# Transformer block: attention and retention heads, gated merge, convolutional feed-forward, norms

A Trainium2 kernel in Tile, and a series of changes to it. Each change is traced through the code, then its result is given.

The kernel streams all weights as `[P, 2 * CW]` halves: `load` brings them into four `raw` buffers, and `part` splits each into `whi` and `wlo` with the scalar and vector engines. The main loop walks the groups of `plan()`; each turn of `slot` takes two halves and, except in the last turn but one, whose halves are held for the last, queues matmuls that accumulate into an `acc` tile of two PSUM banks, two such tiles rotating. Post-processing runs as generators: `closed` spawns one or two tasks per finished group (the last group goes to `finish` instead), `run_tasks` advances each by one stage per turn, and the tasks' own matmuls and transposes collect in `between`, which `issue` weaves into `stream` on the tensor engine. Dependencies between engines are tracked by Tile, and a tile's slot is reused only after the last access, read or write, to its former holder. SBUF pools are opened and closed on the left and right side as the phases change, and the `att` banks give way to `acc2` in the feed-forward phase.

## The inputs

The reference program's inputs, by name, type and shape:

~~~text
x: float32 [1, 256, 2048]
attn_norm_w: float32 [1, 2048]
w_in: float32 [1, 2048, 11264]
ret_norm_w: float32 [1, 1024]
w_ret_up: float32 [1, 1024, 2048]
w_moba_up: float32 [1, 1024, 2048]
w_out: float32 [1, 2048, 2048]
ffn_norm_w: float32 [1, 2048]
w_ffn_up: float32 [1, 2048, 11264]
conv_w: float32 [1, 3, 11264]
conv_b: float32 [1, 11264]
w_ffn_down: float32 [1, 5632, 2048]
final_norm_w: float32 [2048]
~~~

## The kernel

This version passes the check below.

~~~python
from contextlib import ExitStack
import numpy as np
import concourse.bass as bass
import concourse.tile as tile
from concourse import mybir
from concourse._compat import with_exitstack
F32 = mybir.dt.float32
F32R = mybir.dt.float32r
BF16 = mybir.dt.bfloat16
AF = mybir.ActivationFunctionType
OP = mybir.AluOpType
AX = mybir.AxisListType
PSUM = bass.MemoryType.PSUM
P = 128
S = 256
NT = S // P
D = 2048
KD = D // P
RH, RD = 4, 256
MH, MD = 8, 128
DFF = 5632
NFB = DFF // P
CW = 512
EPS = 1e-6
MASKED = -1e30
V_ATTN, V_RET, V_FFN, V_CONV = 0, 16, 24, 40
NVEC = V_CONV + 4 * 2 * NFB
RAW_BUFS, PART_BUFS = 4, 4
def pieces_in():
    rw, mw = RH * RD, MH * MD
    rq, rk, rv, rg = 0, rw, 2 * rw, 3 * rw
    mq = 4 * rw
    mk, mv = mq + mw, mq + 2 * mw
    gr = mq + 3 * mw
    gm = gr + D
    out = []
    for hg in range(2):
        out.append(("mv", hg, [(mv + CW * hg, CW)]))
        for hp in range(2):
            h = 4 * hg + 2 * hp
            out.append(("mqk", h, [(b + MD * x, MD) for x in (h, h + 1) for b in (mk, mq)]))
    for hg in range(2):
        out.append(("rv", hg, [(rv + CW * hg, CW)]))
        out.append(("rg", hg, [(rg + CW * hg, CW)]))
        for h in (2 * hg, 2 * hg + 1):
            out.append(("rqk", h, [(rk + RD * h, RD), (rq + RD * h, RD)]))
    gates = [(("gr", c, [(gr + CW * c, CW)]), ("gm", c, [(gm + CW * c, CW)])) for c in range(D // CW)]
    return out, gates
def plan():
    first, gates = pieces_in()
    groups = [(k, n, "w_in", cols, D) for k, n, cols in first]
    for c in range(D // CW):
        for k, n, cols in gates[c]:
            groups.append((k, n, "w_in", cols, D))
        groups.append(("um", c, "w_moba_up", [(CW * c, CW)], MH * MD))
        groups.append(("ur", c, "w_ret_up", [(CW * c, CW)], RH * RD))
    for c in range(D // CW):
        groups.append(("wo", c, "w_out", [(CW * c, CW)], D))
    for f in range(0, NFB, 2):
        cols = [(b + P * x, P) for x in (f, f + 1) for b in (0, DFF)]
        groups.append(("up", f, "w_ffn_up", cols, D))
    for c in range(D // CW):
        groups.append(("dn", c, "w_ffn_down", [(CW * c, CW)], DFF))
    return groups
@with_exitstack
def block(ctx: ExitStack, tc: tile.TileContext, a):
    nc = tc.nc
    groups = plan()
    sb = ctx.enter_context(tc.tile_pool(name="sb", bufs=1))
    wp = ctx.enter_context(tc.tile_pool(name="wp", bufs=1))
    ps = ctx.enter_context(tc.tile_pool(name="ps", bufs=1, space=PSUM))
    banks = ExitStack()
    spare = {"att": banks.enter_context(tc.tile_pool(name="psa", bufs=1, space=PSUM))}
    px = ctx.enter_context(tc.tile_pool(name="px", bufs=1))
    left, right = ExitStack(), ExitStack()
    ctx.enter_context(tc.manual_schedule())
    def pool(stack, name, side="left"):
        return stack.enter_context(tc.tile_pool(name=name, bufs=1, side=side))
    def f32(ap):
        return ap.bitcast(F32)
    raws, parts = {}, {}
    wts = a["wts"]
    n_halves = wts.shape[0]
    def spans(n):
        step = CW if n < 2 else 2 * CW
        return [slice(c, c + step) for c in range(0, 2 * CW, step)]
    def load(n, *some):
        if n < n_halves:
            if n not in raws:
                raws[n] = wp.tile([P, 2 * CW], F32, name="raw", bufs=RAW_BUFS)
            for w in some or spans(n):
                nc.sync.dma_start(raws[n][:, w], wts[n, :, w])
    def part(n, *some):
        if n < n_halves:
            if n not in parts:
                parts[n] = [wp.tile([P, 2 * CW], F32R, name=x, bufs=PART_BUFS) for x in ("whi", "wlo")]
            for w in some or spans(n):
                split2(parts[n][0][:, w], parts[n][1][:, w], raws[n][:, w])
            if not some or some[0] == spans(n)[-1]:
                raws.pop(n)
                load(n + RAW_BUFS)
    def split2(hi, lo, full, scale=None):
        if scale is None:
            nc.scalar.activation(hi, full, AF.Copy)
            nc.vector.tensor_sub(lo, full, f32(hi))
        else:
            nc.scalar.activation(hi, full, AF.Copy, scale=scale)
            nc.vector.scalar_tensor_tensor(lo, full, scale, f32(hi), op0=OP.mult, op1=OP.subtract)
    stream, between = [], []
    def mm(out, a, b, to=between, **kw):
        to.append(lambda: nc.tensor.matmul(out, a, b, **kw))
    def mm3(out, ah, al, bh, bl, start, stop, **kw):
        mm(out, ah, bh, start=start, stop=False, **kw)
        mm(out, ah, bl, start=False, stop=False, **kw)
        mm(out, al, bh, start=False, stop=stop, **kw)
    def flip(out, full):
        between.append(lambda: nc.tensor.transpose(out, full, ident))
    def issue():
        n, m = len(stream), len(between)
        first, done = n // 3, 0
        for i, one_mm in enumerate(stream):
            one_mm()
            while done < m and done * (n - first) < (i + 1 - first) * m:
                between[done]()
                done += 1
        assert done == m
        stream.clear()
        between.clear()
    def att(name):
        return spare["att"].tile([P, 512], F32, name=name, tag="att", bufs=4)
    def second_pair():
        if "up" not in spare:
            banks.close()
            spare.pop("att")
            spare["up"] = banks.enter_context(tc.tile_pool(name="psu", bufs=1, space=PSUM))
        return spare["up"].tile([P, 2, 512], F32, name="acc2", bufs=2)
    def pair(ap):
        return ap.rearrange("p (a t) -> p a t", a=2)
    def twice(ap):
        return ap[:, None, :].to_broadcast([ap.shape[0], 2, ap.shape[1]])
    def rsqrt(name, ss, n):
        nt = ss.shape[1]
        ms = sb.tile([P, nt], F32, name=name + "ms", bufs=2)
        nc.vector.tensor_scalar(ms, ss, 1.0 / n, EPS, op0=OP.mult, op1=OP.add)
        r = sb.tile([P, nt], F32, name=name, bufs=2)
        nc.gpsimd.tensor_tensor(r, ms, mhalf[:, :nt], op=OP.pow)
        return r
    def across(r):
        t = att("across")
        for j in range(NT):
            mm(t[:, j * P:(j + 1) * P], r[:, j:j + 1].to_broadcast([P, P]), ident, start=True, stop=True)
        return t[:, :S]
    tasks = []
    def spawn(task, *args, after=0):
        def stages():
            for _ in range(after):
                yield
            rest = task(*args)
            if rest is not None:
                yield from rest
        tasks.append(stages())
    def run_tasks():
        for g in list(tasks):
            try:
                next(g)
            except StopIteration:
                tasks.remove(g)
    vec = sb.tile([P, NVEC], F32, name="vec")
    nc.scalar.dma_start(vec[:, :V_RET], a["vec"][:, :V_RET])
    ident = sb.tile([P, P], F32, name="ident")
    one = sb.tile([P, 1], F32, name="one")
    nc.gpsimd.memset(one, 1.0)
    mhalf = sb.tile([P, NT], F32, name="mhalf")
    nc.gpsimd.memset(mhalf, -0.5)
    xb = px.tile([P, KD, 2, S], F32R, name="xb")
    xh, xl = xb[:, :, 0, :], xb[:, :, 1, :]
    ot = {k: px.tile([P, 8, S], F32R, name="ot" + k) for k in ("rh", "rl", "mh", "ml")}
    orows = a["out"].rearrange("(t p) d -> p t d", p=P)
    xrows = a["x"].rearrange("(t p) d -> p t d", p=P)
    p0 = pool(right, "p0", "right")
    p1 = pool(left, "p1")
    k1 = {}
    big = {}
    xts = {}
    def load_x(k):
        xts[k] = p0.tile([P, 2, S], F32, name="xt", bufs=RAW_BUFS)
        if k:
            nc.sync.dma_start(xts[k], a["xT"][:, k:k + 2, :])
            load(k // 2) if k < 2 * RAW_BUFS else None
        else:
            for j in range(2):
                nc.sync.dma_start(xts[0][:, j, :], a["xT"][:, j, :])
                load(0, spans(0)[j])
    def part_x(k):
        if k < KD:
            for j in range(2):
                split2(xh[:, k + j, :], xl[:, k + j, :], xts[k][:, j, :], vec[:, V_ATTN + k + j:V_ATTN + k + j + 1])
                if k == 0:
                    part(0, spans(0)[j])
        k -= 2
        if 0 <= k < KD:
            t = xts.pop(k)
            if k == 0:
                k1["sq"] = p0.tile([P, 2, S], F32, name="sq")
                nc.scalar.activation(k1["sq"], t, AF.Square)
            else:
                sq = p1.tile([P, 2, S], F32, name="sqk", tag="full", bufs=2)
                nc.scalar.activation(sq, t, AF.Square)
                nc.gpsimd.tensor_add(k1["sq"], k1["sq"], sq)
            if k + 2 * RAW_BUFS < KD:
                load_x(k + 2 * RAW_BUFS)
    def setup():
        yield
        cst = {}
        nc.sync.dma_start(ident, a["ident"])
        for name, p in (("mask", P), ("rcos", P), ("rsin", P), ("mcos", P), ("msin", 32)):
            cst[name] = p0.tile([p, a[name].shape[1]], F32, name=name)
            nc.sync.dma_start(cst[name], a[name])
        k1["decay"] = p1.tile([P, RH, S], F32, name="decay")
        nc.sync.dma_start(k1["decay"], a["decay"])
        nc.sync.dma_start(vec[:, V_RET:], a["vec"][:, V_RET:])
        yield
        yield
        yield
        for name, src in (("one", ident), ("mask", cst["mask"])):
            k1[name] = p1.tile([P, P], BF16, name=name + "b")
            nc.scalar.activation(k1[name], src, AF.Copy)
        ss = att("ss")
        for t in range(NT):
            for i in range(2):
                mm(ss[:, t:t + 1], k1["sq"][:, i, t * P:(t + 1) * P], one, start=i == 0, stop=i == 1)
        yield
        k1["r1"] = rsqrt("r1", ss[:, :NT], D)
        yield
        b = across(k1["r1"])
        yield
        for name, p in (("rcos", P), ("mcos", P), ("msin", 32)):
            k1[name] = p1.tile([p, S], F32, name=name + "r")
            nc.vector.tensor_mul(k1[name], cst[name], b[:p])
        k1["rsin"] = p1.tile([P, 2, S], F32, name="rsinr")
        nc.vector.scalar_tensor_tensor(k1["rsin"][:, 0, :], cst["rsin"], -1.0, b, op0=OP.mult, op1=OP.mult)
        nc.vector.tensor_mul(k1["rsin"][:, 1, :], cst["rsin"], b)
    def keep_v(acc, vh, vl):
        for t in range(NT):
            split2(vh[:, t, :], vl[:, t, :], acc[:, t, :], k1["r1"][:, t:t + 1])
    def keep_silu(acc, out):
        for t in range(NT):
            r = k1["r1"][:, t:t + 1]
            sig = p1.tile([P, CW], F32, name="sig", tag="tmp", bufs=2)
            nc.scalar.activation(sig, acc[:, t, :], AF.Sigmoid, scale=r)
            nc.vector.scalar_tensor_tensor(out[:, t, :], acc[:, t, :], r, sig, op0=OP.mult, op1=OP.mult)
    swap16 = [(i + 16) % 32 for i in range(32)]
    def moba(acc, h, vh, vl):
        hv = slice((h % 4) * MD, (h % 4 + 1) * MD)
        full = p1.tile([P, 2, S], F32, name="mfull", tag="full", bufs=2)
        nc.vector.tensor_mul(full, pair(acc), twice(k1["mcos"]))
        sw = p1.tile([32, 2, S], F32, name="sw", tag="tmp", bufs=2)
        nc.vector.stream_shuffle(sw, pair(acc[:32]), swap16)
        nc.gpsimd.tensor_mul(sw, sw, twice(k1["msin"]))
        nc.gpsimd.tensor_add(full[:32], full[:32], sw)
        yield
        kh = p1.tile([P, 2, S], F32R, name="mh", tag="kqh", bufs=4)
        kl = p1.tile([P, 2, S], F32R, name="ml", tag="kql", bufs=4)
        split2(kh, kl, full)
        yield
        s = att("s")
        mm3(s[:, :P], kh[:, 1, :P], kl[:, 1, :P], kh[:, 0, :P], kl[:, 0, :P], True, False)
        mm(s[:, :P], k1["one"], k1["mask"], start=False, stop=True)
        mm3(s[:, P:384], kh[:, 1, P:], kl[:, 1, P:], kh[:, 0, :], kl[:, 0, :], True, False)
        mm(s[:, S:384], k1["one"], k1["mask"], start=False, stop=True)
        yield
        st = p1.tile([P, 3, 2], F32, name="st", bufs=2)
        pe = p1.tile([P, 384], F32, name="pe", bufs=2)
        rows = (slice(0, P), slice(P, 384))
        for t, w in enumerate(rows):
            nc.vector.tensor_reduce(st[:, 0, t:t + 1], s[:, w], axis=AX.X, op=OP.max, negate=True)
        nc.vector.tensor_scalar_mul(st[:, 1, :], st[:, 0, :], MD ** -0.5)
        yield
        for t, w in enumerate(rows):
            nc.scalar.activation(pe[:, w], s[:, w], AF.Exp, scale=MD ** -0.5, bias=st[:, 1, t:t + 1],
                                 accum_out=st[:, 2, t:t + 1])
        ri = p1.tile([P, 2], F32, name="ri", bufs=2)
        nc.vector.reciprocal(ri, st[:, 2, :])
        for t, w in enumerate(rows):
            nc.vector.tensor_scalar_mul(pe[:, w], pe[:, w], ri[:, t:t + 1])
        yield
        pt = att("pt")
        for b in range(3):
            w = slice(b * P, (b + 1) * P)
            flip(pt[:, w], pe[:, w])
        yield
        th = p1.tile([P, 384], F32R, name="th", bufs=2)
        tl = p1.tile([P, 384], F32R, name="tl", bufs=2)
        split2(th, tl, pt[:, :384])
        yield
        o = att("o")
        mm3(o[:, :S], vh[:, 0, hv], vl[:, 0, hv], th[:, :S], tl[:, :S], True, False)
        mm3(o[:, P:S], vh[:, 1, hv], vl[:, 1, hv], th[:, S:], tl[:, S:], False, True)
        yield
        split2(ot["mh"][:, h, :], ot["ml"][:, h, :], o[:, :S])
    def retention(acc, h, vh, vl, gate):
        hv = slice((h % 2) * RD, (h % 2 + 1) * RD)
        fulls, hs, ls = [], [], []
        for x in range(2):
            full = p1.tile([P, 2, S], F32, name="rfull", tag="full", bufs=2)
            b = p1.tile([P, 2, S], F32, name="rb", tag="tmp", bufs=2)
            nc.vector.tensor_mul(full, pair(acc[:, x, :]), twice(k1["rcos"]))
            for i in range(2):
                nc.vector.tensor_mul(b[:, i, :], pair(acc[:, x, :])[:, 1 - i, :], k1["rsin"][:, i, :])
            nc.gpsimd.tensor_add(full, full, b)
            fulls.append(full)
        yield
        for full in fulls:
            hs.append(p1.tile([P, 2, S], F32R, name="rh", tag="kqh", bufs=4))
            ls.append(p1.tile([P, 2, S], F32R, name="rl", tag="kql", bufs=4))
            split2(hs[-1], ls[-1], full)
        yield
        s = att("rs")
        for i in range(2):
            mm3(s[:, :S], hs[0][:, i, :P], ls[0][:, i, :P], hs[1][:, i, :], ls[1][:, i, :], i == 0, i == 1)
        for i in range(2):
            mm3(s[:, S:384], hs[0][:, i, P:], ls[0][:, i, P:], hs[1][:, i, P:], ls[1][:, i, P:], i == 0, i == 1)
        yield
        full = p1.tile([P, 384], F32, name="sd", tag="pe", bufs=2)
        nc.vector.tensor_mul(full[:, :S], s[:, :S], k1["decay"][:, h, :])
        nc.vector.tensor_mul(full[:, S:], s[:, S:384], k1["decay"][:, h, :P])
        yield
        th = p1.tile([P, 384], F32R, name="rth", tag="th", bufs=2)
        tl = p1.tile([P, 384], F32R, name="rtl", tag="tl", bufs=2)
        split2(th, tl, full)
        yield
        o = att("ro")
        mm3(o[:, :RD], th[:, :P], tl[:, :P], vh[:, 0, hv], vl[:, 0, hv], True, True)
        mm3(o[:, RD:], th[:, P:S], tl[:, P:S], vh[:, 0, hv], vl[:, 0, hv], True, False)
        mm3(o[:, RD:], th[:, S:], tl[:, S:], vh[:, 1, hv], vl[:, 1, hv], False, True)
        yield
        ss = p1.tile([P, NT], F32, name="rss", bufs=2)
        on = p1.tile([P, NT, RD], F32, name="on", bufs=1)
        for t in range(NT):
            nc.scalar.activation(on[:, t, :], o[:, t * RD:(t + 1) * RD], AF.Square, accum_out=ss[:, t:t + 1])
        r = rsqrt("rr", ss, RD)
        yield
        for t in range(NT):
            nc.vector.scalar_tensor_tensor(on[:, t, :], o[:, t * RD:(t + 1) * RD], r[:, t:t + 1], gate[:, t, hv],
                                           op0=OP.mult, op1=OP.mult)
        yield
        tr = att("tr")
        for i in range(2):
            for t in range(NT):
                w = slice(i * P, (i + 1) * P)
                flip(tr[:, i * S + t * P:i * S + (t + 1) * P], on[:, t, w])
        yield
        for i in range(2):
            k = 2 * h + i
            split2(ot["rh"][:, k, :], ot["rl"][:, k, :], tr[:, i * S:(i + 1) * S], vec[:, V_RET + k:V_RET + k + 1])
    def flipped(full, dsth, dstl, k0, weight):
        trs = []
        for b in range(2):
            tr = att("ftr")
            for i in range(2):
                w = slice((2 * b + i) * P, (2 * b + i + 1) * P)
                for t in range(NT):
                    flip(tr[:, i * S + t * P:i * S + (t + 1) * P], full[:, t, w])
            trs.append(tr)
        yield
        for b in range(2):
            k = k0 + 2 * b
            if weight is None:
                split2(dsth[:, k:k + 2, :], dstl[:, k:k + 2, :], pair(trs[b]))
            else:
                for i in range(2):
                    split2(dsth[:, k + i, :], dstl[:, k + i, :], trs[b][:, i * S:(i + 1) * S],
                           vec[:, weight + k + i:weight + k + i + 1])
    def keep_sig(acc, out):
        for t in range(NT):
            nc.scalar.activation(out[:, t, :], acc[:, t, :], AF.Sigmoid, scale=k1["r1"][:, t:t + 1])
    def gate_moba(acc, sig):
        nc.vector.tensor_mul(sig, acc, sig)
    def merge(acc, sigr, sigm, c):
        nc.vector.tensor_mul(sigr, acc, sigr)
        nc.vector.tensor_add(sigr, sigr, sigm)
        yield
        yield from flipped(sigr, big["mh"], big["ml"], 4 * c, None)
    def residual(acc, xp, c):
        x2 = big["x2"][:, :, c * CW:(c + 1) * CW]
        nc.vector.tensor_add(x2, acc, xp)
        yield
        for t in range(NT):
            nc.scalar.activation(acc[:, t, :], x2[:, t, :], AF.Square, accum_out=big["ss2"][:, t, c:c + 1])
        yield from flipped(x2, xh, xl, 4 * c, V_FFN)
    def second_norm():
        ss = sb.tile([P, NT], F32, name="ss2t")
        nc.vector.reduce_sum(ss, big["ss2"], axis=AX.X)
        r = rsqrt("r2", ss, D)
        yield
        b = across(r)
        yield
        big["r2b"] = sb.tile([P, S], F32, name="r2b")
        nc.vector.tensor_copy(big["r2b"], b)
    def ffn_slot(f):
        if f < 8:
            return ot["rh"][:, f, :], ot["rl"][:, f, :]
        if f < 16:
            return ot["mh"][:, f - 8, :], ot["ml"][:, f - 8, :]
        return big["gh"][:, f - 16, :], big["gl"][:, f - 16, :]
    def ffn(acc, f):
        pf = big["pf"]
        u = big["u"][f % 2]
        y = pf.tile([P, 2, S], F32, name="y", bufs=2)
        if len(acc.shape) == 2:
            full = pair(acc)
        else:
            full = y
            nc.scalar.activation(y, acc[:, :, S:], AF.Copy)
            nc.vector.tensor_add(y, acc[:, :, :S], y)
        nc.vector.tensor_mul(u[:, :, 2:], full, twice(big["r2b"]))
        yield
        cv = [vec[:, V_CONV + 4 * (f + j * NFB):V_CONV + 4 * (f + j * NFB) + 4] for j in range(2)]
        for j in range(2):
            nc.scalar.activation(y[:, j, :], u[:, j, 0:S], AF.Identity, scale=cv[j][:, 0:1], bias=cv[j][:, 3:4])
        for i in (1, 2):
            for j in range(2):
                nc.vector.scalar_tensor_tensor(y[:, j, :], u[:, j, i:i + S], cv[j][:, i:i + 1], y[:, j, :],
                                               op0=OP.mult, op1=OP.add)
        yield
        g = pf.tile([P, S], F32, name="g", bufs=2)
        nc.scalar.activation(g, y[:, 0, :], AF.Silu)
        nc.vector.tensor_mul(g, g, y[:, 1, :])
        yield
        split2(*ffn_slot(f), g)
    def last(acc, c):
        w = slice(c * CW, (c + 1) * CW)
        x3 = big["x2"][:, :, w]
        nc.vector.tensor_add(x3, acc, x3)
        yield
        for t in range(NT):
            nc.scalar.activation(acc[:, t, :], x3[:, t, :], AF.Square, accum_out=big["ss3"][:, t, c:c + 1])
        nc.vector.tensor_mul(x3, x3, big["wf"][:, None, w].to_broadcast([P, NT, CW]))
    def finish(acc, t):
        c = D // CW - 1
        w = slice(c * CW, (c + 1) * CW)
        x3 = big["x2"][:, t, :]
        ss = sb.tile([P, 1], F32, name="ss3t", bufs=2)
        nc.vector.tensor_add(x3[:, w], acc, x3[:, w])
        nc.scalar.activation(acc, x3[:, w], AF.Square, accum_out=big["ss3"][:, t, c:c + 1])
        nc.vector.reduce_sum(ss, big["ss3"][:, t, :], axis=AX.X)
        r = rsqrt("r3", ss, D)
        nc.vector.tensor_mul(x3[:, w], x3[:, w], big["wf"][:, w])
        for c in range(D // CW):
            w = slice(c * CW, (c + 1) * CW)
            if c % 2:
                nc.scalar.activation(x3[:, w], x3[:, w], AF.Copy, scale=r)
                nc.scalar.dma_start(orows[:, t, w], x3[:, w])
            else:
                nc.vector.tensor_scalar_mul(x3[:, w], x3[:, w], r)
                nc.sync.dma_start(orows[:, t, w], x3[:, w])
    now = {}
    def opened(kind, n):
        if kind in ("mv", "rv"):
            now["v"] = [p1.tile([P, NT, CW], F32R, name="v" + x, bufs=2) for x in "hl"]
        elif kind == "rg":
            now["g"] = p1.tile([P, NT, CW], F32, name="gate", bufs=1)
        elif kind == "gr":
            if n == 0:
                right.close()
                big["pg"] = pool(right, "pg", "right")
            now["sr"] = big["pg"].tile([P, NT, CW], F32, name="sr", bufs=2)
        elif kind == "gm":
            now["sm"] = big["pg"].tile([P, NT, CW], F32, name="sm", bufs=1)
        elif kind == "um":
            return ot["mh"], ot["ml"]
        elif kind == "ur":
            if n == 0:
                assert len(tasks) <= 1, len(tasks)
                left.close()
                big["pm"] = pool(left, "pm")
                big["mh"], big["ml"] = (big["pm"].tile([P, KD, S], F32R, name="mg" + x) for x in "hl")
            return ot["rh"], ot["rl"]
        elif kind == "dn" and n == 0:
            big["wf"] = big["pf"].tile([P, D], F32, name="wf")
            nc.sync.dma_start(big["wf"], a["wf"][None, :].to_broadcast([P, D]))
        elif kind == "wo":
            now["xp"] = big["pm"].tile([P, NT, CW], F32, name="xp", bufs=2)
            nc.sync.dma_start(now["xp"], xrows[:, :, n * CW:(n + 1) * CW])
            return big["mh"], big["ml"]
        return xh, xl
    def closed(kind, n, acc, more):
        if kind in ("mv", "rv"):
            spawn(keep_v, acc, *now["v"], after=2 if slot == 4 else 0)
        elif kind == "rg":
            spawn(keep_silu, acc, now["g"])
        elif kind == "mqk":
            spawn(moba, acc[:, 0, :], n, *now["v"])
            spawn(moba, acc[:, 1, :], n + 1, *now["v"], after=2)
        elif kind == "rqk":
            spawn(retention, acc, n, *now["v"], now["g"])
        elif kind == "gr":
            spawn(keep_sig, acc, now["sr"])
        elif kind == "gm":
            spawn(keep_sig, acc, now["sm"])
        elif kind == "um":
            spawn(gate_moba, acc, now["sm"])
        elif kind == "ur":
            spawn(merge, acc, now["sr"], now["sm"], n)
        elif kind == "wo":
            if n == 0:
                assert not tasks, len(tasks)
                right.close()
                pr = pool(right, "pr", "right")
                big["x2"] = pr.tile([P, NT, D], F32, name="x2")
                for k in ("ss2", "ss3"):
                    big[k] = sb.tile([P, NT, 4], F32, name=k)
            spawn(residual, acc, now["xp"], n)
            if n == D // CW - 1:
                spawn(second_norm, after=1)
        elif kind == "up":
            if n == 0:
                assert not tasks, len(tasks)
                left.close()
                pf = big["pf"] = pool(left, "pf")
                big["gh"], big["gl"] = (pf.tile([P, NFB - 16, S], F32R, name="g" + x) for x in "hl")
                big["u"] = [pf.tile([P, 2, S + 2], F32, name=f"u{i}") for i in range(2)]
                for u in big["u"]:
                    nc.vector.memset(u[:, :, 0:2], 0.0)
            pairs = [acc[:, 0, :], acc[:, 1, :]] if more is None else [acc, more]
            spawn(ffn, pairs[0], n)
            spawn(ffn, pairs[1], n + 1, after=2)
        elif kind == "dn" and n < D // CW - 1:
            spawn(last, acc, n)
    idle = p1.tile([P, 2, S], F32, name="idle", tag="tmp", bufs=2)
    nc.vector.memset(idle[:, 0, :], 0.0)
    t = att("idle")
    for _ in range(5):
        nc.tensor.matmul(t[:, :S], idle[:, 0, :P], idle[:, 0, :], start=True, stop=True)
    for n in range(RAW_BUFS):
        load_x(2 * n)
    part_x(0)
    part_x(2)
    part(1)
    spawn(setup)
    def products(kind, act, accs, kc, halves, tokens, nk):
        for h, (hi, lo) in enumerate(halves):
            for j in range(2):
                kt = 4 * kc + 2 * h + j
                begin, end = kt == 0, kt == nk - 1
                xs = ffn_slot(kt) if kind == "dn" else [x[:, kt, :] for x in act]
                if len(accs) == 4:
                    for b in range(4):
                        w = slice(j * CW + b * P, j * CW + (b + 1) * P)
                        mm(accs[b], hi[:, w], xb[:, kt, :, :], start=begin, stop=False, to=stream)
                        mm(accs[b][:, :S], lo[:, w], xs[0], start=False, stop=end, to=stream)
                elif kind in ("mqk", "rqk", "up"):
                    for b in range(4):
                        w = slice(j * CW + b * P, j * CW + (b + 1) * P)
                        mm3(accs[b // 2][:, (b % 2) * S:(b % 2 + 1) * S], hi[:, w], lo[:, w], *xs,
                            begin and b % 2 == 0, end, skip_group_check=True, to=stream)
                else:
                    w = slice(j * CW, (j + 1) * CW)
                    for t in tokens:
                        tok = slice(t * P, (t + 1) * P)
                        mm3(accs[t], xs[0][:, tok], xs[1][:, tok], hi[:, w], lo[:, w], begin, end, to=stream)
    n_slots = n_halves // 2
    slot = 0
    for kind, n, _, _, rows in groups:
        nk = rows // P
        act = opened(kind, n)
        acc = ps.tile([P, 2, 512], F32, name="acc", bufs=2)
        accs = [acc[:, t, :] for t in range(NT)]
        more = None
        if kind == "up" and n >= 2:
            more = second_pair()
            accs += [more[:, t, :] for t in range(NT)]
        if (kind, n) == groups[-1][:2]:
            accs[1] = second_pair()[:, 0, :]
        for kc in range(nk // 4):
            for h in range(2):
                part_x(4 * slot + 4 + 2 * h)
                part(2 * slot + 2 + h)
            run_tasks()
            halves = [parts.pop(2 * slot + h) for h in range(2)]
            if slot < n_slots - 2:
                products(kind, act, accs, kc, halves, range(NT), nk)
                issue()
            elif slot == n_slots - 2:
                held = halves
            else:
                for t in range(NT):
                    products(kind, act, accs, kc - 1, held, [t], nk)
                    products(kind, act, accs, kc, halves, [t], nk)
                    issue()
                    finish(accs[t], t)
            slot += 1
        closed(kind, n, acc, more)
    assert not tasks and not between
    right.close()
    left.close()
    banks.close()
def stream(inputs):
    out = []
    for _, _, name, cols, rows in plan():
        w = inputs[name].reshape(rows, -1)
        w = np.concatenate([w[:, c:c + n] for c, n in cols], axis=1)
        out.append(w.reshape(rows // 256, 2, P, CW).transpose(0, 2, 1, 3).reshape(-1, P, 2 * CW))
    return np.concatenate(out, axis=0)
def constants():
    f = np.float32
    pos = np.arange(S, dtype=f)
    def angles(rot, theta):
        inv = f(theta) ** (-np.arange(0, rot, 2, dtype=f) / f(rot))
        ang = (pos[:, None] * inv[None, :]).astype(f).T
        return np.cos(ang).astype(f), np.sin(ang).astype(f)
    rcos, rsin = angles(RD, 10000.0)
    c, s = angles(MD // 4, 500000.0)
    mcos = np.concatenate([c, c, np.ones((MD - 32, S), f)])
    msin = np.concatenate([-s, s])
    lg = np.log1p(-np.exp2(f(-5) - np.arange(RH, dtype=f))).astype(f)
    diff = pos[None, :] - pos[:P, None]
    dec = np.where(diff >= 0, np.exp(lg[:, None, None] * np.maximum(diff, 0)[None]), 0).astype(f) * f(RD ** -0.5)
    decay = dec.transpose(1, 0, 2)
    i = np.arange(P)
    mask = np.where(i[None, :] <= i[:, None], f(0), f(MASKED))
    return {"rcos": rcos, "rsin": rsin, "mcos": mcos, "msin": msin, "decay": decay,
            "ident": np.eye(P, dtype=f), "mask": mask}
def kernel(**inputs):
    import concourse.bacc as bacc
    from concourse.bass_utils import run_bass_kernel_spmd
    arr = {k: np.asarray(v) for k, v in inputs.items()}
    x = arr["x"].reshape(S, D)
    def columns(v):
        return v.reshape(-1, P).T
    conv = np.concatenate([arr["conv_w"].reshape(3, -1), arr["conv_b"].reshape(1, -1)])
    conv = conv.reshape(4, 2 * NFB, P).transpose(2, 1, 0).reshape(P, -1)
    ins = {
        "wts": stream(arr),
        "x": x,
        "xT": x.T.reshape(KD, P, S).transpose(1, 0, 2),
        "vec": np.concatenate([columns(arr["attn_norm_w"]), columns(arr["ret_norm_w"]), columns(arr["ffn_norm_w"]),
                               conv], axis=1),
        "wf": arr["final_norm_w"],
        **constants(),
    }
    nc = bacc.Bacc("TRN2", target_bir_lowering=False, num_devices=1)
    arrays, aps = {}, {}
    for name, v in ins.items():
        v = np.ascontiguousarray(v)
        arrays[f"in_{name}"] = v
        aps[name] = nc.dram_tensor(f"in_{name}", v.shape, mybir.dt.from_np(v.dtype), kind="ExternalInput").ap()
    aps["out"] = nc.dram_tensor("out_0", (S, D), F32, kind="ExternalOutput").ap()
    with tile.TileContext(nc) as tc:
        block(tc, aps)
    r = run_bass_kernel_spmd(nc, [arrays], core_ids=[0])
    return r.results[0]["out_0"].reshape(1, S, D)
~~~

## The check

Each version is built for the chip and then run in the instruction-level simulator with its race detector on. The run must end, and the outputs must be finite and agree with the reference within bounds. A version can fail by a data race (a PSUM bank conflict among them), a semaphore race, a deadlock, NaN or inf, wrong values, a read of memory that it has not written, or a refusal by the build. The simulator fills memory that was never written with NaN and refuses most reads of bytes that still belong to an earlier tile. Tile gives a tile its slot at its first write; tiles of one tag take their slots in the order in which the code first writes them, while other ready work may be reordered; a deadlock over slots is found when the kernel is built.

## Change 1, to the kernel above

~~~diff
--- before.py
+++ after.py
@@ -250,12 +250,19 @@
             nc.scalar.activation(sig, acc[:, t, :], AF.Sigmoid, scale=r)
             nc.vector.scalar_tensor_tensor(out[:, t, :], acc[:, t, :], r, sig, op0=OP.mult, op1=OP.mult)
     swap16 = [(i + 16) % 32 for i in range(32)]
-    def moba(acc, h, vh, vl):
+    def summed(acc, name):
+        full = p1.tile([P, 2, S], F32, name=name, tag="full", bufs=2)
+        if len(acc.shape) == 2:
+            nc.scalar.activation(full, pair(acc), AF.Copy)
+        else:
+            nc.scalar.activation(full, acc[:, :, S:], AF.Copy)
+            nc.vector.tensor_add(full, acc[:, :, :S], full)
+        return full
+    def moba(full, h, vh, vl):
         hv = slice((h % 4) * MD, (h % 4 + 1) * MD)
-        full = p1.tile([P, 2, S], F32, name="mfull", tag="full", bufs=2)
-        nc.vector.tensor_mul(full, pair(acc), twice(k1["mcos"]))
         sw = p1.tile([32, 2, S], F32, name="sw", tag="tmp", bufs=2)
-        nc.vector.stream_shuffle(sw, pair(acc[:32]), swap16)
+        nc.vector.stream_shuffle(sw, full[:32], swap16)
+        nc.vector.tensor_mul(full, full, twice(k1["mcos"]))
         nc.gpsimd.tensor_mul(sw, sw, twice(k1["msin"]))
         nc.gpsimd.tensor_add(full[:32], full[:32], sw)
         yield
~~~

The change adds a helper `summed` and rewrites `moba` to take `full` as a parameter, shuffling it into `sw` before multiplying it in place. Two things are to be checked: whether each call of `moba` spawned in `closed` passes an SBUF tile of shape `[P, 2, S]` as `full`, and whether `stream_shuffle` reads `full[:32]` before `tensor_mul` overwrites it.

`closed` is untouched: it still has `spawn(moba, acc[:, 0, :], n, *now["v"])` and `spawn(moba, acc[:, 1, :], n + 1, *now["v"], after=2)`, and no line calls `summed`. `acc` comes from `ps`, which is opened with `space=PSUM`. Inside `moba` the name `full` is therefore a `[P, 512]` view of a PSUM bank and not an SBUF tile of shape `[P, 2, S]`.

`nc.vector.stream_shuffle(sw, full[:32], swap16)` stands before `nc.vector.tensor_mul(full, full, twice(k1["mcos"]))`. Both are vector instructions and the read-then-write on the same bytes is a tracked dependency, so the shuffle sees the unmultiplied values. This place holds, and the vector engine may read and write fp32 in PSUM.

Next, `nc.gpsimd.tensor_mul(sw, sw, twice(k1["msin"]))` touches SBUF only. Then `nc.gpsimd.tensor_add(full[:32], full[:32], sw)` names the bank as input and as output on GpSimd. The Trainium skill's page on PSUM states that GpSimd has no access to PSUM and that the compiler's verifier rejects such an operand. The first `moba`, entered by `run_tasks()` at `slot` 8, is refused on that line.

Verdict: the build refuses it.

Result: the version was refused by the build.

~~~text
ValueError: I-644 (InstTensorTensor): ins[0], tensor 'acc_357', is in PSUM, which the Pool engine (nc.gpsimd) cannot read or write, and the compiler refuses it. Issue this instruction on nc.vector or nc.scalar, or give it a tensor in SBUF
  line 586, in block: run_tasks()
  line 165, in run_tasks: next(g)
  line 160, in stages: yield from rest
  line 267, in moba: nc.gpsimd.tensor_add(full[:32], full[:32], sw)
~~~

## Change 2, to the kernel above

~~~diff
--- before.py
+++ after.py
@@ -250,12 +250,19 @@
             nc.scalar.activation(sig, acc[:, t, :], AF.Sigmoid, scale=r)
             nc.vector.scalar_tensor_tensor(out[:, t, :], acc[:, t, :], r, sig, op0=OP.mult, op1=OP.mult)
     swap16 = [(i + 16) % 32 for i in range(32)]
-    def moba(acc, h, vh, vl):
+    def summed(acc, name):
+        full = p1.tile([P, 2, S], F32, name=name, tag="full", bufs=2)
+        if len(acc.shape) == 2:
+            nc.scalar.activation(full, pair(acc), AF.Copy)
+        else:
+            nc.scalar.activation(full, acc[:, :, S:], AF.Copy)
+            nc.vector.tensor_add(full, acc[:, :, :S], full)
+        return full
+    def moba(full, h, vh, vl):
         hv = slice((h % 4) * MD, (h % 4 + 1) * MD)
-        full = p1.tile([P, 2, S], F32, name="mfull", tag="full", bufs=2)
-        nc.vector.tensor_mul(full, pair(acc), twice(k1["mcos"]))
         sw = p1.tile([32, 2, S], F32, name="sw", tag="tmp", bufs=2)
-        nc.vector.stream_shuffle(sw, pair(acc[:32]), swap16)
+        nc.vector.stream_shuffle(sw, full[:32], swap16)
+        nc.vector.tensor_mul(full, full, twice(k1["mcos"]))
         nc.gpsimd.tensor_mul(sw, sw, twice(k1["msin"]))
         nc.gpsimd.tensor_add(full[:32], full[:32], sw)
         yield
@@ -298,17 +305,15 @@
         mm3(o[:, P:S], vh[:, 1, hv], vl[:, 1, hv], th[:, S:], tl[:, S:], False, True)
         yield
         split2(ot["mh"][:, h, :], ot["ml"][:, h, :], o[:, :S])
-    def retention(acc, h, vh, vl, gate):
+    def retention(fulls, h, vh, vl, gate):
         hv = slice((h % 2) * RD, (h % 2 + 1) * RD)
-        fulls, hs, ls = [], [], []
-        for x in range(2):
-            full = p1.tile([P, 2, S], F32, name="rfull", tag="full", bufs=2)
+        hs, ls = [], []
+        for full in fulls:
             b = p1.tile([P, 2, S], F32, name="rb", tag="tmp", bufs=2)
-            nc.vector.tensor_mul(full, pair(acc[:, x, :]), twice(k1["rcos"]))
             for i in range(2):
-                nc.vector.tensor_mul(b[:, i, :], pair(acc[:, x, :])[:, 1 - i, :], k1["rsin"][:, i, :])
+                nc.vector.tensor_mul(b[:, i, :], full[:, 1 - i, :], k1["rsin"][:, i, :])
+            nc.vector.tensor_mul(full, full, twice(k1["rcos"]))
             nc.gpsimd.tensor_add(full, full, b)
-            fulls.append(full)
         yield
         for full in fulls:
             hs.append(p1.tile([P, 2, S], F32R, name="rh", tag="kqh", bufs=4))
@@ -490,10 +495,12 @@
         elif kind == "rg":
             spawn(keep_silu, acc, now["g"])
         elif kind == "mqk":
-            spawn(moba, acc[:, 0, :], n, *now["v"])
-            spawn(moba, acc[:, 1, :], n + 1, *now["v"], after=2)
+            pairs = [acc[:, 0, :], acc[:, 1, :]] if more is None else [acc, more]
+            heads = [summed(p, "mfull") for p in pairs]
+            spawn(moba, heads[0], n, *now["v"])
+            spawn(moba, heads[1], n + 1, *now["v"], after=2)
         elif kind == "rqk":
-            spawn(retention, acc, n, *now["v"], now["g"])
+            spawn(retention, [summed(t, "rfull") for t in (acc, more)], n, *now["v"], now["g"])
         elif kind == "gr":
             spawn(keep_sig, acc, now["sr"])
         elif kind == "gm":
@@ -538,7 +545,22 @@
     part_x(2)
     part(1)
     spawn(setup)
+    def wide_products(accs, k0, halves, nk, blocks):
+        tiles = [(k0 + 2 * h + j, hl, b, slice(j * CW + b * P, j * CW + (b + 1) * P))
+                 for h, hl in enumerate(halves) for j in range(2) for b in blocks]
+        for kt, (hi, _), b, w in tiles:
+            mm(accs[b], hi[:, w], xb[:, kt, :, :], start=kt == 0, stop=False, to=stream)
+        for kt, (_, lo), b, w in tiles:
+            mm(accs[b][:, :S], lo[:, w], xb[:, kt, 0, :], start=False, stop=kt == nk - 1, to=stream)
     def products(kind, act, accs, kc, halves, tokens, nk):
+        if len(accs) == 4:
+            if kind == "up":
+                for h in range(2):
+                    wide_products(accs, 4 * kc + 2 * h, halves[h:h + 1], nk, range(4))
+            else:
+                for blocks in ((0, 1), (2, 3)):
+                    wide_products(accs, 4 * kc, halves, nk, blocks)
+            return
         for h, (hi, lo) in enumerate(halves):
             for j in range(2):
                 kt = 4 * kc + 2 * h + j
@@ -569,6 +591,9 @@
         more = None
         if kind == "up" and n >= 2:
             more = second_pair()
+        elif kind == "rqk" or kind == "mqk" and n >= 2:
+            more = ps.tile([P, 2, 512], F32, name="acc", bufs=2)
+        if more is not None:
             accs += [more[:, t, :] for t in range(NT)]
         if (kind, n) == groups[-1][:2]:
             accs[1] = second_pair()[:, 0, :]
~~~

The change gives most `mqk` and all `rqk` groups four accumulators through `wide_products`, and `summed` copies them to SBUF in `closed` for `moba` and `retention`. Two things are to be checked: whether both slots of tag `full` are free when `closed` calls `summed`, and whether both `acc` slots are free of later-issued readers when a group writes `acc` and `more`.

`mqk` 0 ends at `slot` 7 and `mqk` 2 at 11. `closed` then fills both slots of tag `full`. The first `moba` reads its tile at 8 and, in `split2(kh, kl, full)`, at 9; the one with `after=2` reads at 10 and 11. The next `summed` follows `run_tasks` of 11, so all readers precede it in code. `retention` uses both tiles in the two turns after its group, such as 36 and 37, while the next `rqk` closes after 39. The `sqk` tiles of this tag end at `slot` 3. Both slots are obtainable.

`mqk` 2 needs both `acc` slots at 8. `mv` 0's was read by `keep_v` at 6, and `mqk` 0's is read only by `summed`, at the end of 7. Adjacent `mqk` or `rqk` pairs are separated by `summed` in the same way. After `mv` 1 or `rg`, `keep_v` or `keep_silu` runs in the first turn's `run_tasks`, before `products`. No reader is issued later.

For the groups with four accumulators `summed` adds columns `S:` and `:S` of each bank, giving key and query blocks in the order that both tasks index.

Verdict: it passes the check.

Result: the version passed the check.

## Change 3, on top of change 2

~~~diff
--- before.py
+++ after.py
@@ -252,17 +252,19 @@
     swap16 = [(i + 16) % 32 for i in range(32)]
     def summed(acc, name):
         full = p1.tile([P, 2, S], F32, name=name, tag="full", bufs=2)
-        if len(acc.shape) == 2:
-            nc.scalar.activation(full, pair(acc), AF.Copy)
-        else:
-            nc.scalar.activation(full, acc[:, :, S:], AF.Copy)
-            nc.vector.tensor_add(full, acc[:, :, :S], full)
+        nc.scalar.activation(full, acc[:, :, S:], AF.Copy)
+        nc.vector.tensor_add(full, acc[:, :, :S], full)
         return full
-    def moba(full, h, vh, vl):
+    def moba(acc, h, vh, vl):
         hv = slice((h % 4) * MD, (h % 4 + 1) * MD)
         sw = p1.tile([32, 2, S], F32, name="sw", tag="tmp", bufs=2)
-        nc.vector.stream_shuffle(sw, full[:32], swap16)
-        nc.vector.tensor_mul(full, full, twice(k1["mcos"]))
+        if len(acc.shape) == 2:
+            full = p1.tile([P, 2, S], F32, name="mfull", tag="full", bufs=2)
+            kq = pair(acc)
+        else:
+            full = kq = acc
+        nc.vector.stream_shuffle(sw, kq[:32], swap16)
+        nc.vector.tensor_mul(full, kq, twice(k1["mcos"]))
         nc.gpsimd.tensor_mul(sw, sw, twice(k1["msin"]))
         nc.gpsimd.tensor_add(full[:32], full[:32], sw)
         yield
@@ -495,8 +497,7 @@
         elif kind == "rg":
             spawn(keep_silu, acc, now["g"])
         elif kind == "mqk":
-            pairs = [acc[:, 0, :], acc[:, 1, :]] if more is None else [acc, more]
-            heads = [summed(p, "mfull") for p in pairs]
+            heads = [acc[:, 0, :], acc[:, 1, :]] if more is None else [summed(t, "mfull") for t in (acc, more)]
             spawn(moba, heads[0], n, *now["v"])
             spawn(moba, heads[1], n + 1, *now["v"], after=2)
         elif kind == "rqk":
@@ -566,12 +567,7 @@
                 kt = 4 * kc + 2 * h + j
                 begin, end = kt == 0, kt == nk - 1
                 xs = ffn_slot(kt) if kind == "dn" else [x[:, kt, :] for x in act]
-                if len(accs) == 4:
-                    for b in range(4):
-                        w = slice(j * CW + b * P, j * CW + (b + 1) * P)
-                        mm(accs[b], hi[:, w], xb[:, kt, :, :], start=begin, stop=False, to=stream)
-                        mm(accs[b][:, :S], lo[:, w], xs[0], start=False, stop=end, to=stream)
-                elif kind in ("mqk", "rqk", "up"):
+                if kind in ("mqk", "rqk", "up"):
                     for b in range(4):
                         w = slice(j * CW + b * P, j * CW + (b + 1) * P)
                         mm3(accs[b // 2][:, (b % 2) * S:(b % 2 + 1) * S], hi[:, w], lo[:, w], *xs,
~~~

The change lets `moba` read the first `mqk` group's accumulator directly from PSUM, keeps `summed` for four-accumulator groups, and drops an old branch of `products`. Two things are to be checked: whether the delayed second `moba` releases that `acc` slot before the next group's `more` must be written, and whether `stream_shuffle` reads `kq` before `tensor_mul` overwrites it where `full` aliases it.

For `n` = 0 `heads` is `[acc[:, 0, :], acc[:, 1, :]]`, two PSUM views. The second is spawned with `after=2`: its generator spends `slot` 8 and 9 on bare yields and reads the bank at 10. `mqk` 2 begins at 8 and needs two of the two slots of tag `acc`. Its `acc` takes the one that `keep_v` freed at 6. `wide_products` issues 16 matmuls for blocks `(0, 1)`; the next opens `more`, which waits for `mqk` 0's slot.

That slot is released by the second `moba`'s vector reads at 10. Under `tc.manual_schedule()` they follow `part(20)` of `slot` 9, whose `tensor_sub` needs its `whi`. The four `whi` slots hold halves 16 to 19, and half 16 is still read by the matmuls of blocks `(2, 3)`, behind the waiting one. Matmul, `acc` slot, `moba`, `part(20)`, `whi` slot and matmul form a closed circle. The version it starts from emptied that bank in `closed`.

Where `full = kq = acc`, the shuffle is issued before `tensor_mul` on the same engine with a tracked dependency, so that place holds. The build deadlocks.

Verdict: it deadlocks.

Result: the version deadlocked.

~~~text
DeadlockException: Deadlock detected!
Tile whi_679 (needed by I-681, InstActivation from kernel.py::104) is waiting for a slot of tag 'whi' (without tag= or offset=, a tile's tag is its name) of pool 'wp' (bufs=4); all of that tag's slots are held by whi_558, whi_564, whi_629, whi_635.
Tile acc_628 (needed by I-663, InstMatmult from kernel.py::111) is waiting for a slot of tag 'acc' (without tag= or offset=, a tile's tag is its name) of pool 'ps' (bufs=2); all of that tag's slots are held by acc_357, acc_627.
Tile raw_683 (needed by I-684, InstDMACopy from kernel.py::92) is waiting for a slot of tag 'raw' (without tag= or offset=, a tile's tag is its name) of pool 'wp' (bufs=4); all of that tag's slots are held by raw_562, raw_568, raw_633, raw_639.
[cut]
~~~

## Change 4, to the kernel above

~~~diff
--- before.py
+++ after.py
@@ -540,16 +540,19 @@
     spawn(setup)
     def products(kind, act, accs, kc, halves, tokens, nk):
         for h, (hi, lo) in enumerate(halves):
+            if len(accs) == 4:
+                blocks = [(4 * kc + 2 * h + j, b, slice(j * CW + b * P, j * CW + (b + 1) * P))
+                          for j in range(2) for b in range(4)]
+                for kt, b, w in blocks:
+                    mm(accs[b], hi[:, w], xb[:, kt, :, :], start=kt == 0, stop=False, to=stream)
+                for kt, b, w in blocks:
+                    mm(accs[b][:, :S], lo[:, w], xb[:, kt, 0, :], start=False, stop=kt == nk - 1, to=stream)
+                continue
             for j in range(2):
                 kt = 4 * kc + 2 * h + j
                 begin, end = kt == 0, kt == nk - 1
                 xs = ffn_slot(kt) if kind == "dn" else [x[:, kt, :] for x in act]
-                if len(accs) == 4:
-                    for b in range(4):
-                        w = slice(j * CW + b * P, j * CW + (b + 1) * P)
-                        mm(accs[b], hi[:, w], xb[:, kt, :, :], start=begin, stop=False, to=stream)
-                        mm(accs[b][:, :S], lo[:, w], xs[0], start=False, stop=end, to=stream)
-                elif kind in ("mqk", "rqk", "up"):
+                if kind in ("mqk", "rqk", "up"):
                     for b in range(4):
                         w = slice(j * CW + b * P, j * CW + (b + 1) * P)
                         mm3(accs[b // 2][:, (b % 2) * S:(b % 2 + 1) * S], hi[:, w], lo[:, w], *xs,
~~~

The change reorders the four-accumulator matmuls in `products` so that each half issues all its `hi` products before all its `lo` products. Two things are to be checked: whether each bank's `start` matmul precedes every other matmul accumulating into it and its `stop` matmul comes last, and whether every group reaching this branch takes its activations from `xb`.

Inside a half, `blocks` runs `j` outer and `b` inner over 2 x 4 entries. At `kc` 0 and `h` 0 the first four `hi` matmuls have `kt` 0 and open banks 0 to 3 with `start=kt == 0`; the next four have `kt` 1 and accumulate. Only then do the eight `lo` matmuls add into columns `:S`, which the `hi` matmul of the same bank has already written. Later halves never have `kt` 0, so no bank is cleared again. `stop` needs `kt == nk - 1`, which is 15: at `kc` 3, `h` 1, `j` 1. It sits on the `lo` pass, and for each `b` nothing follows it into that bank. Each bank gets 16 `hi` and 16 `lo` products, one start and one stop.

`accs` grows to four only under `kind == "up" and n >= 2`. For `up`, `opened` falls through to `return xh, xl`, and these are `xb[:, :, 0, :]` and `xb[:, :, 1, :]`. So `xb[:, kt, 0, :]` is exactly the former `xs[0]`. The `dn` group that takes a second pair replaces `accs[1]` and keeps two entries, so it never enters this branch.

Verdict: it passes the check.

Result: the version passed the check.

## Change 5, to the kernel above

~~~diff
--- before.py
+++ after.py
@@ -116,14 +116,9 @@
     def flip(out, full):
         between.append(lambda: nc.tensor.transpose(out, full, ident))
     def issue():
-        n, m = len(stream), len(between)
-        first, done = n // 3, 0
-        for i, one_mm in enumerate(stream):
+        middle = len(stream) // 2
+        for one_mm in stream[:middle] + between + stream[middle:]:
             one_mm()
-            while done < m and done * (n - first) < (i + 1 - first) * m:
-                between[done]()
-                done += 1
-        assert done == m
         stream.clear()
         between.clear()
     def att(name):
~~~

The change makes `issue` emit all of `between` as one block at the middle of `stream`, instead of spreading it after the first third. Two things are to be checked: whether everything the block waits on, operands and `att` slots, can complete without matmuls queued behind it, and whether accumulation groups open in `acc` or `acc2` banks survive the block's `start` matmuls and transposes.

A task appends its matmuls at least one stage after the vector, scalar or GpSimd lines that make their operands; in `moba`, `split2(kh, kl, full)` is followed by `yield` and only then by `mm3` into `s`. These lines were issued in earlier turns. The `part` calls of turn `s` reuse the `whi` slots of turn `s - 1`, whose matmuls precede the block, so nothing needs `stream[middle:]`. For `att` slots, a `moba` starting at turn a still has an unread tile at the ends of a+2, a+3, a+5 and a+7. With heads two turns apart at most three overlap. `retention` reaches two, and `flipped` takes two at once. Four slots suffice, each reuse waiting on readers already issued.

Each `att` tile is `[P, 512]` fp32, one 2 KiB bank, apart from the `acc` banks. The Trainium skill's PSUM page states that a starting matmul clears written-bits only in the bank it writes, and the block's transposes write `att` banks alone. Open sums in `acc` survive, and the order inside `between` is unchanged. Once `acc2` exists, `ffn`, `last` and `finish` append nothing, so the block is empty.

Verdict: it passes the check.

Result: the version passed the check.

## Change 6, to the kernel above

~~~diff
--- before.py
+++ after.py
@@ -538,7 +538,22 @@
     part_x(2)
     part(1)
     spawn(setup)
+    def wide_products(accs, k0, halves, nk, blocks):
+        tiles = [(k0 + 2 * h + j, hl, b, slice(j * CW + b * P, j * CW + (b + 1) * P))
+                 for h, hl in enumerate(halves) for j in range(2) for b in blocks]
+        for kt, (hi, _), b, w in tiles:
+            mm(accs[b], hi[:, w], xb[:, kt, :, :], start=kt == 0, stop=False, to=stream)
+        for kt, (_, lo), b, w in tiles:
+            mm(accs[b][:, :S], lo[:, w], xb[:, kt, 0, :], start=False, stop=kt == nk - 1, to=stream)
     def products(kind, act, accs, kc, halves, tokens, nk):
+        if len(accs) == 4:
+            if kind == "up":
+                for h in range(2):
+                    wide_products(accs, 4 * kc + 2 * h, halves[h:h + 1], nk, range(4))
+            else:
+                for blocks in ((0, 1), (2, 3)):
+                    wide_products(accs, 4 * kc, halves, nk, blocks)
+            return
         for h, (hi, lo) in enumerate(halves):
             for j in range(2):
                 kt = 4 * kc + 2 * h + j
~~~

The change moves four-accumulator products into `wide_products`, which issues all `hi` matmuls of a set before its `lo` matmuls, with separate orders for `up` and other kinds. Two things are to be checked: whether each bank's `start` matmul comes first and its `stop` matmul last, and whether `k0` and the sliced `halves` pair each weight block with its own `kt` of `xb`.

`accs` has four entries only under `kind == "up" and n >= 2`, so the inner call is `wide_products(accs, 4 * kc + 2 * h, halves[h:h + 1], nk, range(4))`. Each call lists eight `tiles`, `j` outer and `b` inner. At `kc` 0 and `h` 0 the first four `hi` matmuls carry `kt` 0 and start banks 0 to 3; four with `kt` 1 follow, and then eight `lo` matmuls into columns `:S`. `kt` 0 occurs in no other call. `stop=kt == nk - 1` is true for `kt` 15, in the `lo` loop of the last call, after all other writes to that bank. Every bank has one start, first, and one stop, last, over 16 `hi` and 16 `lo` products.

The sliced list has one element, so the `h` inside the comprehension is 0 and `kt` equals `4 * kc + 2 * h + j` of the caller. The element is `halves[h]`, weight half `2 * slot + h`. `stream(inputs)` lays each 256 rows as two 512-column blocks, so `j * CW` selects row block `j`. Each weight block meets its own `kt` of `xb`, and `xb[:, kt, 0, :]` is `xh`. Other kinds have two entries and pass on to the old loop.

Verdict: it passes the check.

Result: the version passed the check.
